# A change to a kernel

A Trainium2 kernel in Tile. Each change is traced through the code before it is run; then its result is given, and at the end why.

## The inputs

From the reference program:

~~~python
D_MODEL = 1024
BATCH = 1
SEQ = 256
DEPTH = 2
N_HEADS = 8
N_KV_HEADS = 2
HEAD_DIM = 64
ATTN_WIDTH = N_HEADS * HEAD_DIM
KV_WIDTH = N_KV_HEADS * HEAD_DIM
WINDOW = 128
ROT_DIM = HEAD_DIM // 4
ROPE_THETA = 500000.0
HGRN_HEADS = 4
HGRN_HEAD_DIM = 128
HGRN_WIDTH = HGRN_HEADS * HGRN_HEAD_DIM
CHUNK = 64
NORM_EPS = 1e-6
MASK_VALUE = -1e30
SPLITS = (ATTN_WIDTH, KV_WIDTH, KV_WIDTH, ATTN_WIDTH,
          HGRN_WIDTH, HGRN_WIDTH, HGRN_WIDTH, HGRN_WIDTH,
          D_MODEL, D_MODEL)
IN_WIDTH = 2 * ATTN_WIDTH + 2 * KV_WIDTH + 4 * HGRN_WIDTH + 2 * D_MODEL
DEPTH_2 = 1
N_ATT_HEADS = 8
ATT_WIDTH = N_ATT_HEADS * HEAD_DIM
Q_BLOCK = 128
CONV_WIDTH = 512
CONV_K = 3
N_GROUPS = 4
EXPERTS_PER_GROUP = 4
N_EXPERTS = N_GROUPS * EXPERTS_PER_GROUP
TOP_K_IN_GROUP = 2
D_EXPERT = 256
PLE_DIM = 256
EPS = 1e-6
NEG_INF = -1e30
PROJ_SIZES = (ATT_WIDTH, ATT_WIDTH, ATT_WIDTH, N_ATT_HEADS,
              CONV_WIDTH, CONV_WIDTH, CONV_WIDTH, D_MODEL, D_MODEL)
def setup_inputs(seed=0):
    out = dict(first_inputs(seed))
    for name, value in second_inputs(seed + 1).items():
        if name != "x":
            out[name + "_2"] = value
    return out
def setup_inputs(seed=0):
    import zlib
    import numpy as np
    out = dict(_drawn_inputs(seed))
    spreads = {}
    factors = {'attn_sinks': 8.0,
     'lb_logits': 6.515,
     'q_norm_g_2': 3.968,
     'k_norm_g_2': 4.785,
     'b_rg_2': 3.176,
     'b_re_2': 21.435,
     'ple_norm_g_2': 6.364}
    for name, (base, spread) in spreads.items():
        noise = np.random.default_rng([zlib.crc32(name.encode()), seed]).standard_normal(out[name].shape)
        drawn = base * np.exp(spread * noise) if base else spread * noise
        out[name] = __import__('jax').numpy.asarray(drawn.astype(out[name].dtype))
    for name, factor in factors.items():
        out[name] = (out[name] * factor).astype(out[name].dtype)
    return out
~~~

## The kernel

This version passes the check below. Parts that the changes do not touch are left out, as marked.

~~~python
from contextlib import ExitStack, contextmanager
from collections import deque
import numpy as np
import concourse.bass as bass
import concourse.tile as tile
from concourse import mybir
F32 = mybir.dt.float32
F32R = mybir.dt.float32r
I32 = mybir.dt.int32
AF = mybir.ActivationFunctionType
OP = mybir.AluOpType
AX = mybir.AxisListType
PSUM = bass.MemoryType.PSUM
# ... lines 14 to 20 left out
NG, EG = 4, 4
NE = NG * EG
NP = NE // 2
CAP = 64
ENGINES = (mybir.EngineType.PE, mybir.EngineType.DVE, mybir.EngineType.Activation, mybir.EngineType.Pool, mybir.EngineType.SP)
def constants():
    i = np.arange(128)
    a, b = i[:, None], i[None, :]
    cols, at = [], {}
    def put(name, arr):
        arr = np.asarray(arr, np.float32).reshape(128, -1)
        at[name] = (sum(c.shape[1] for c in cols), arr.shape[1])
        cols.append(arr)
    put("ident", a == b)
# ... lines 35 to 38 left out
    put("ones", np.ones((128, 128)))
# ... lines 40 to 68 left out
def lay_out(w_in, w_up_attn, w_up_hgrn, w_out, w_in_2, w_out_att_2, w_out_conv_2, w_o_2,
# ... lines 70 to 101 left out
    for q in range(NP + 1):
        if q < NP:
# ... lines 104 to 123 left out
def build(tc, h, units, at, n_keep, out):
    nc = tc.nc
    es = ExitStack()
    with es:
        g = Ctx()
        g.nc, g.tc, g.h, g.at = nc, tc, h, at
        g.off = 0
        g.wp = es.enter_context(tc.tile_pool(name="weights", bufs=1))
        g.keep = es.enter_context(tc.tile_pool(name="keep", bufs=1))
        g.acc = es.enter_context(tc.tile_pool(name="acc", bufs=4, space=PSUM))
        g.sm = es.enter_context(tc.tile_pool(name="sm", bufs=4, space=PSUM))
        g.units = units
        g.mid = es.enter_context(tc.tile_pool(name="mid", bufs=1))
        g.nt4 = 27
        start(g, n_keep)
        with tc.tile_pool(name="first", bufs=1) as pool:
            g.p = pool
            last = second_mix(g, *first_block(g))
        with tc.tile_pool(name="moe", bufs=1, reuse_waits="tile") as pool:
            g.p = pool
            ple_out(g, out, moe(g, last))
def bcast(ap, n=128):
    return bass.AP(tensor=ap.tensor, offset=ap.offset, ap=[[0, n]] + [list(x) for x in ap.ap])
class Stream:
    RAW = 3
    def __init__(self, g):
        self.g = g
        self.loaded = self.split = self.taken = 0
        self.raw, self.half = {}, {}
# ... lines 153 to 155 left out
        self.bufs, self.slack = 9, 0
# ... lines 157 to 165 left out
        self.room, self.spare = deque(), {"raw": 0, "t4": 0}
    def give(self, *kinds):
        g = self.g
        self.room.extend(kinds)
        while self.room and (self.order or self.early):
            kind = self.room.popleft()
            i = (self.early if kind == "t8" else self.order).popleft()
            tag, off, w = g.units[i]
            src = g.h["w_all"][off:off + 128 * w].rearrange("(p c) -> p c", p=128)
            h = w // 2
            if kind == "t4":
                self.pieces[i] = [t4(g, "wx", F32, (128, 1040))[:, :h] for _ in range(2)]
                for c, t in enumerate(self.pieces[i]):
                    self.queue(t, src[:, c * h:(c + 1) * h])
            else:
                if kind == "t8":
                    t = t8(g, "wx8", F32, (128, 2048))
                else:
                    t = g.wp.tile([128, 2080], F32, tag="raw", name="raw", bufs=3)
                self.queue(t[:, :w], src)
                self.pieces[i] = t[:, :h], t[:, h:w]
            self.kinds[i] = kind
        if not self.order:
            self.loaded = max(self.loaded, self.plain1)
    def queue(self, out, src):
        with self.g.tc.issue_after(self.issued.ins) if self.issued is not None else ExitStack():
# ... lines 192 to 197 left out
    def refill(self):
        done = [i for i in sorted(self.kinds) if i < self.used]
        self.give(*(k for k in map(self.kinds.pop, done) if k != "t8"))
        if self.loaded >= self.plain1:
# ... lines 202 to 208 left out
            if self.behind:
                self.prepare(2 * self.plain1 + min(self.spare["t4"], 2 * self.spare["raw"], self.cap))
    def after(self, *ins):
        self.behind = [i.ins for i in ins]
# ... lines 213 to 216 left out
            t = g.wp.tile([128, 2080], F32, tag="raw", name="raw", bufs=3)
# ... lines 218 to 226 left out
    def prepare(self, upto):
        g = self.g
        while self.split < min(upto, self.limit, self.low + self.bufs):
# ... lines 230 to 234 left out
            hi = t4(g, "whi", F32R, (128, 1040))
            lo = t4(g, "wlo", F32R, (128, 1040))
            with ahead(g, -10), ExitStack() as es:
                for ins in self.behind:
                    es.enter_context(g.tc.issue_after(ins))
                a = g.nc.scalar.copy(hi[:, :w], raw)
                b = g.nc.vector.tensor_sub(lo[:, :w], raw, hi[:, :w].bitcast(F32))
            self.last = a, b
            self.half[i] = (hi, lo, w)
# ... lines 244 to 249 left out
    def take(self, tag, n):
# ... lines 251 to 254 left out
        hi, lo, w = self.half[i]
        v = lambda t: t[:, :w].rearrange("p (k c) -> p k c", c=n)
        return i, v(hi), v(lo)
    def free(self, i):
        self.done.add(i)
        del self.half[i]
# ... lines 261 to 270 left out
class Act:
    def __init__(self, hi, lo, have=()):
        self.hi, self.lo, self.have = hi, lo, set(have)
class Filler:
# ... lines 275 to 283 left out
    def fill_now(self, n):
        done = 0
        while done < n and self.q:
            try:
# ... lines 288 to 290 left out
                self.g.st.pump()
# ... lines 292 to 301 left out
def mm3(g, out, wl, wr, first, last):
# ... lines 303 to 306 left out
    nc.tensor.matmul(out, al, bh, start=False, stop=last)
def rows_job(g, specs, act, n, nk=KT, per=None, tile_first=False):
    hT, lT = act.hi, act.lo
    per = per or max(1, min(1024 // n, nk // 2))
    nh = nk // per
    def part(t, ps, j, hi, lo):
        s = slice(t * 128, (t + 1) * 128)
        for k in range(per):
            kk = j * per + k
            mm3(g, ps[:, :n], (hT[:, kk, s], lT[:, kk, s]), (hi[:, k], lo[:, k]), kk == 0, kk == nk - 1)
    if tile_first:
        held = {}
        for t in range(2):
            for tag, evac in specs:
                ps = g.acc.tile([128, 512], F32, tag="acc", name="acc")
                for j in range(nh):
                    while t not in act.have:
                        yield WAIT
                    if t == 0:
                        held[tag, j] = g.st.take(tag, n)
                    i, hi, lo = held[tag, j]
                    part(t, ps, j, hi, lo)
                    if t:
                        g.st.free(i)
# ... lines 331 to 334 left out
    else:
        for tag, evac in specs:
# ... lines 337 to 339 left out
            for jj in range(0, nh, 2):
                held = {}
                for t in range(2):
                    for j in range(jj, min(jj + 2, nh)):
                        if t == 0:
                            held[j] = g.st.take(tag, n)
                        i, hi, lo = held[j]
                        part(t, ps[t], j, hi, lo)
                        if t:
                            g.st.free(i)
# ... lines 350 to 353 left out
def cols_job(g, tag, act, ncol, evac, nk=KT):
# ... lines 355 to 358 left out
    hT, lT = act.hi, act.lo
    for c in range(ncol // 128):
        if c % 2 == 0:
            ps = g.acc.tile([128, 2, 256], F32, tag="acc", name="acc")
        if c * 128 % w == 0:
            i, hi, lo = g.st.take(tag, w)
        o = c * 128 % w
        for k in range(nk):
            s = slice(o, o + 128)
            mm3(g, ps[:, c % 2], (hi[:, k, s], lo[:, k, s]), (hT[:, k], lT[:, k]),
# ... lines 369 to 371 left out
        if (c + 1) * 128 % w == 0:
            g.st.free(i)
# ... lines 374 to 377 left out
def start(g, n_keep):
    nc, h = g.nc, g.h
    g.st = Stream(g)
# ... lines 381 to 383 left out
    o, n = g.at["ident"]
    nc.sync.dma_start(out=g.x[0], in_=h["x"][0, 0:128, :])
    nc.scalar.dma_start(out=g.const[:, o:o + n], in_=h["const"][:, o:o + n])
    def c(name, n=0):
        o, k = g.at[name]
        return g.const[:, o:o + (n or k)]
    g.c = c
    g.half = g.keep.tile([128, 8], F32, name="half")
    nc.vector.memset(g.half, -0.5)
    g.zero = t4(g, "zero")[:, 0]
    nc.gpsimd.memset(g.zero, 0.0)
    warm_up(g, 6)
def warm_up(g, n):
    ps = g.sm.tile([128, 512], F32, tag="s", name="warm")
    for i in range(n):
        g.nc.tensor.matmul(ps[:, 0:256], g.zero[:, 0:128], g.zero, start=True, stop=True)
def rsqrt_mean(g, out, ss, n, scale=1.0, eps=EPS):
    nc = g.nc
    nc.vector.tensor_scalar(out, ss, scale / n, eps * scale, op0=OP.mult, op1=OP.add)
    nc.gpsimd.tensor_tensor(out, out, g.half[:, :out.shape[-1]], op=OP.pow)
class MeanRoot:
# ... lines 405 to 407 left out
    def half(self, c):
        s = slice(c * 512, (c + 1) * 512)
        self.g.nc.scalar.activation(self.scr[:, s], self.x[:, s], AF.Square, accum_out=self.ss[:, c:c + 1])
    def end(self):
        g, ss = self.g, self.ss
        r = g.p.tile([128, 1], F32, tag="rs", name="rs", bufs=2)
# ... lines 414 to 416 left out
def norm_scale(g, x, wb, h, r, behind=None):
    nc = g.nc
    with g.tc.issue_after(behind.ins) if behind is not None else ExitStack():
        for c in range(2):
            s = slice(c * 512, (c + 1) * 512)
            nc.vector.scalar_tensor_tensor(h[:, s], x[:, s], r, wb[:, s], op0=OP.mult, op1=OP.mult)
def double_norm(g, x, wf, wb):
    nc = g.nc
    y, h = t4(g, "y", shape=(128, DM)), t4(g, "h", shape=(128, DM))
    m = MeanRoot(g, x, h)
    ss = g.p.tile([128, 2], F32, tag="ss2", name="ss2")
    for c in range(2):
        s = slice(c * 512, (c + 1) * 512)
        m.half(c)
# ... lines 431 to 439 left out
    for c in range(2):
        s = slice(c * 512, (c + 1) * 512)
        nc.vector.scalar_tensor_tensor(h[:, s], y[:, s], q, wb[:, s], op0=OP.mult, op1=OP.mult)
        nc.scalar.activation(x[:, s], y[:, s], AF.Copy, scale=r)
    return h
def split_to(g, hi, lo, src):
    return g.nc.scalar.copy(hi, src), g.nc.vector.tensor_sub(lo, src, hi.bitcast(F32))
def transpose_split(g, src, dst, t, b0, nb):
    nc = g.nc
    s = slice(t * 128, (t + 1) * 128)
    for b in range(b0, nb, 4):
        ps = g.sm.tile([128, 4, 128], F32, tag="s", name="tr")
        for k in range(4):
            nc.tensor.transpose(ps[:, k], src[:, (b + k) * 128:(b + k + 1) * 128], g.c("ident"))
        last = split_to(g, dst.hi[:, b:b + 4, s], dst.lo[:, b:b + 4, s], ps)
    if nb == dst.hi.shape[1]:
        dst.have.add(t)
    return last
def normed(g, wb, hT, before):
# ... lines 459 to 461 left out
    def squares(t):
        h[t] = t4(g, "h", shape=(128, DM))
        mr[t] = MeanRoot(g, g.x[t], h[t])
        for c in range(2):
            mr[t].half(c)
    def rest(t, fill, behind=None):
        norm_scale(g, g.x[t], wb, h[t], mr[t].end(), behind)
        for b in (0, 4):
            if fill:
                fl.fill((4 if b else 6) if t else 3)
            last = transpose_split(g, h[t], hT, t, b, b + 4)
        return last
    if before is None:
        for t in range(2):
            squares(t)
        last = rest(0, False)
        warm_up(g, 3)
        g.st.after(*last)
        g.st.prepare(1)
        g.st.after()
        return rest(1, False, last[1])
    for t in range(2):
# ... lines 484 to 486 left out
        last = rest(t, True)
    return last
def load_row(g, tag, src, n=DM):
    t = g.p.tile([128, n], F32, tag=tag, name=tag, bufs=g.nwb if tag == "wb" else 1)
    g.nc.sync.dma_start(out=t, in_=bcast(src))
    return t
def first_setup(g):
    nc, h, p = g.nc, g.h, g.p
    n = g.at["ident"][1]
# ... lines 496 to 502 left out
def rope_tables(g):
# ... lines 504 to 507 left out
    half = np.arange(8, dtype=np.float32)
    for i, f in enumerate(np.power(np.float32(500000.0), -half * np.float32(2.0 / 16)).astype(np.float32)):
# ... lines 510 to 533 left out
def t4(g, name, dt=F32, shape=(128, 4, 256)):
    return g.mid.tile(list(shape), dt, tag="t4", name=name, bufs=g.nt4)
class Pair:
    def __init__(self, g, name, dt=F32):
        self.lazy = Lazy(lambda: t4(g, name, dt, (128, 2, 512)))
# ... lines 539 to 541 left out
    return g.mid.tile(list(shape), dt, tag="t8", name=name, bufs=4)
# ... lines 543 to 545 left out
def first_block(g):
    nc, h, p, fl = g.nc, g.h, g.p, g.fl
    g.nt2, g.nwb = 4, 2
    wb = load_row(g, "wb", h["norm_w"][0])
    nc.sync.dma_start(out=g.x[1], in_=h["x"][0, 128:256, :])
    last = None
    for l in range(2):
        last = first_layer(g, l, wb, last)
        wb = load_row(g, "wb", h["norm_w"][1] if l == 0 else h["final_norm_w"])
    return last, wb
# ... lines 556 to 569 left out
def spread_bound(g):
    nc = g.nc
    both = Pair(g, "lb")
    ps = g.sm.tile([128, 4, 128], F32, tag="s", name="lbp")
    for a in range(4):
        nc.tensor.matmul(ps[:, a], g.c("ident")[0:4, a:a + 1].to_broadcast([4, 128]), g.lbr, start=True, stop=True)
    ps = ps.rearrange("p a d -> p (a d)")
    nc.scalar.copy(both[0], ps)
    nc.vector.tensor_scalar(both[1], ps, -1.0, 1.0, op0=OP.mult, op1=OP.add)
    return both[0], both[1]
def first_layer(g, l, wb, last):
# ... lines 581 to 585 left out
    qh = Lazy(lambda: t4(g, "qhT"))
# ... lines 587 to 596 left out
    def evac_i(t, ps):
        nc.scalar.copy(v[t], ps)
# ... lines 599 to 603 left out
    def evac_kv(t, ps):
        va[t] = p.tile([128, 128], F32, tag="va", name="va", bufs=2)
        nc.scalar.copy(qk[t][:, 8:10, :], ps[:, 0:128].rearrange("p (g d) -> p g d", g=2))
        nc.scalar.copy(va[t], ps[:, 128:256])
# ... lines 608 to 612 left out
    zT = Lazy(lambda: t4(g, "zT"))
# ... lines 614 to 635 left out
    end = normed(g, wb, hT, last)
    if l == 0:
        with g.tc.issue_after(end[0].ins), g.tc.issue_after(end[1].ins):
# ... lines 639 to 643 left out
    g.st.bufs, g.st.slack = 6, 1
    bT.hi, bT.lo = t4(g, "bTh", F32R), t4(g, "bTl", F32R)
# ... lines 646 to 650 left out
    g.st.bufs, g.st.slack = 8, 0
# ... lines 652 to 659 left out
        g.nc.vector.scalar_tensor_tensor(s, s, 1.0, ps, op0=OP.add, op1=OP.mult)
    return f
def merge(g, aT, gate):
    nc, fl = g.nc, g.fl
    g.mT = Act(t8(g, "mTh", F32R), t8(g, "mTl", F32R))
    def evac_a(c, ps):
        s, m = gate_of(gate, "a", c), gate_of(gate, "b", c)
        nc.vector.scalar_tensor_tensor(s, s, 1.0, ps, op0=OP.add, op1=OP.mult)
        nc.vector.tensor_add(m, m, s)
        hi, lo = (x[:, 2 * c:2 * c + 2] for x in (g.mT.hi, g.mT.lo))
        nc.scalar.activation(hi, m, AF.Copy, scale=0.5)
        nc.vector.scalar_tensor_tensor(lo, m, 0.5, hi.bitcast(F32), op0=OP.mult, op1=OP.subtract)
    fl.add(cols_job(g, "upa", aT, 1024, evac_a, nk=4))
    fl.all()
def out_job(g, tag, order, held):
    nc = g.nc
    hT, lT = g.mT.hi, g.mT.lo
    for c, ts in order:
        ps = {t: g.acc.tile([128, 512], F32, tag="acc", name="acc") for t in ts}
        for j in range(4):
            for t in ts:
                if (c, j) not in held:
                    held[c, j] = [g.st.take(tag, 512), 0]
                i, hi, lo = held[c, j][0]
                s = slice(t * 128, (t + 1) * 128)
                for k in range(2):
                    kk = 2 * j + k
                    mm3(g, ps[t], (hT[:, kk, s], lT[:, kk, s]), (hi[:, k], lo[:, k]), kk == 0, kk == KT - 1)
                held[c, j][1] += 1
                if held[c, j][1] == 2:
                    g.st.free(i)
# ... lines 691 to 694 left out
def project_out(g, tag, mixed=False):
    held = {}
    g.st.bufs, g.st.slack = 9, 0
    g.fl.all()
    if mixed:
        first, last = [(0, (0, 1)), (1, (0,))], [(1, (1,))]
    else:
        first, last = [(0, (0,)), (1, (0,))], [(0, (1,)), (1, (1,))]
    g.fl.add(out_job(g, tag, first, held))
    g.fl.all()
    return g.fl.add(out_job(g, tag, last, held))
def hgrn(g, l, f, kin, qh, v, gs, bT, jg):
# ... lines 707 to 710 left out
    for src, dst, name in ((f, F, "fTp"), (kin, K, "kTp")):
        for t in range(2):
            ps = g.sm.tile([128, 4, 128], F32, tag="s", name=name)
            for a in range(4):
                nc.tensor.transpose(ps[:, a], src[t][:, a * 128:(a + 1) * 128], g.c("ident"))
            nc.scalar.copy(dst[:, :, t * 128:(t + 1) * 128], ps)
    nc.vector.tensor_mul(Q, qh, F)
    fl.fill(3)
    for t in range(2):
        ts = slice(t * 128, (t + 1) * 128)
        ps = g.sm.tile([128, 4, 128], F32, tag="s", name="sc")
        for a in range(4):
            nc.tensor.matmul(ps[:, a], K[:, a, ts], qh[:, a, ts], start=True, stop=True)
        nc.vector.tensor_mul(A[:, 4 * t:4 * t + 4], ps, g.c("ident").unsqueeze(1).to_broadcast([128, 4, 128]))
# ... lines 725 to 727 left out
    t_all, at = t2(g, "T"), 0
    T2 = t2(g, "T2", shape=(128, 4, 128))
    for i, w in enumerate(LEVELS):
        ps = g.sm.tile([128, 8, 64], F32, tag="s", name="sc")
# ... lines 732 to 754 left out
    ps = g.sm.tile([128, 8, 64], F32, tag="s", name="sc")
# ... lines 756 to 759 left out
    nc.scalar.copy(A[0:64, :, 64:128], ps[0:64])
    for x, d in ((K[:, :, 0:64], T[:, :, 1:2]), (Q[:, :, 192:256], T[:, :, 2:3])):
        nc.vector.tensor_mul(x, x, d.to_broadcast([128, 4, 64]))
    ps = g.sm.tile([128, 4, 128], F32, tag="s", name="kdp")
    for a in range(4):
        nc.tensor.transpose(ps[:, a], K[:, a, 0:128], g.c("ident"))
    kd = t2(g, "kd", shape=(128, 4, 128))
    nc.scalar.copy(kd, ps)
    fl.fill(2)
    vt = [v[t].rearrange("p (a d) -> p a d", d=128) for t in range(2)]
    ps = g.sm.tile([128, 4, 128], F32, tag="s", name="U")
# ... lines 771 to 773 left out
    nc.scalar.copy(S, ps)
    pso = []
    for t in range(2):
        ps = g.sm.tile([128, 4, 128], F32, tag="s", name="o")
# ... lines 778 to 785 left out
    for t in range(2):
# ... lines 787 to 789 left out
        nc.vector.tensor_reduce(r, o, op=OP.add, axis=AX.X)
# ... lines 791 to 796 left out
def attention(g, l, qk, va, zT, jz):
    nc, p, fl = g.nc, g.p, g.fl
    qT = t4(g, "qT")
    kT = p.tile([128, 256], F32, tag="kTa", name="kTa")
    psk = g.sm.tile([128, 256], F32, tag="s", name="kTp")
    for t in range(2):
# ... lines 803 to 811 left out
        flat = qk[t].rearrange("p h d -> p (h d)")
        ps = g.sm.tile([128, 4, 128], F32, tag="s", name="qTp")
        for j in range(4):
            nc.tensor.transpose(ps[:, j], flat[:, j * 128:(j + 1) * 128], g.c("ident"))
        nc.tensor.transpose(psk[:, t * 128:(t + 1) * 128], flat[:, 512:640], g.c("ident"))
        nc.scalar.copy(qT[:, :, t * 128:(t + 1) * 128], ps)
        nc.scalar.copy(kT[:, t * 128:(t + 1) * 128], psk[:, t * 128:(t + 1) * 128])
    aT = Act(t4(g, "aTh", F32R), t4(g, "aTl", F32R), (0, 1))
    sink = g.sinks[l]
    for t in range(2):
# ... lines 822 to 826 left out
        def add_mask(out, ps, nh, hs):
# ... lines 828 to 830 left out
        ps = g.sm.tile([128, 4, 128], F32, tag="s", name="aTp")
# ... lines 832 to 839 left out
        split_to(g, aT.hi[:, :, ts], aT.lo[:, :, ts], a)
    return aT
def probabilities(g, steps, nk, dots, add_mask, sink=None):
    nc, p, fl = g.nc, g.p, g.fl
    n = nk * 128
    P = t8(g, "P", shape=(128, 8, n)) if nk > 1 else t4(g, "P", shape=(128, 8, n))
    m = p.tile([128, 3, 8], F32, tag="m", name="m", bufs=2)
    nh = 4 // nk
    for j0 in range(0, 4, nh):
        ps = [g.sm.tile([128, nh, n], F32, tag="s", name="S") for _ in range(2)]
        for j in range(nh):
            for half in range(2):
                dots(ps[half][:, j], j0 + j, half)
        for half in range(2):
            hs = slice(4 * half + j0, 4 * half + j0 + nh)
            add_mask(P[:, hs], ps[half], nh, hs)
            nc.vector.tensor_reduce(m[:, 0, hs], P[:, hs], op=OP.max, axis=AX.X)
# ... lines 857 to 866 left out
    for half in range(2):
        hs = slice(4 * half, 4 * half + 4)
        if sink is not None:
            nc.vector.tensor_add(m[:, 2, hs], m[:, 1, hs], m[:, 2, hs])
        nc.vector.reciprocal(m[:, 1, hs], m[:, 2, hs])
        for j in range(4 * half, 4 * half + 4):
            nc.vector.tensor_scalar(P[:, j], P[:, j], m[:, 1, j:j + 1], None, op0=OP.mult)
        fl.fill(steps[1 + half])
        PT.append(t4(g, "PT", shape=(128, nk, 4, 128)))
        for b in range(nk):
            ps = g.sm.tile([128, 4, 128], F32, tag="s", name="PTp")
            for j in range(4):
                nc.tensor.transpose(ps[:, j], P[:, 4 * half + j, b * 128:(b + 1) * 128], g.c("ident"))
            nc.scalar.copy(PT[half][:, b], ps)
    fl.fill(1)
    return PT
def second_mix(g, last, wf):
    nc, h, p, fl = g.nc, g.h, g.p, g.fl
    wb = load_row(g, "wb", h["attn_norm_g_2"][0])
# ... lines 886 to 897 left out
    def evac_norm(store, scale):
        def f(t, ps):
# ... lines 900 to 903 left out
            nc.vector.tensor_reduce(r, s, op=OP.add, axis=AX.X)
# ... lines 905 to 907 left out
    def evac_v(c):
        def f(t, ps):
            if c == 0:
                nc.scalar.copy(v[t][:, 0:260], ps[:, 0:260])
                return
            nc.scalar.copy(v[t][:, 260:512], ps[:, 0:252])
# ... lines 914 to 922 left out
    cc_, y_ = Lazy(lambda: t4(g, "cc")), Lazy(lambda: t4(g, "y"))
    def evac_cc(c, ps):
        nc.scalar.copy(cc_()[:, 2 * c:2 * c + 2], ps)
    def evac_cu(c, ps):
        cc, y = cc_(), y_()
        if c == 0:
            u_.append(t4(g, "u", shape=(128, 4, 258)))
# ... lines 930 to 937 left out
    def evac_cb(c, ps):
        s, y = slice(2 * c, 2 * c + 2), y_()
        if c == 0:
            cT.hi, cT.lo = t4(g, "cTh", F32R), t4(g, "cTl", F32R)
        nc.vector.tensor_mul(y[:, s], y[:, s], ps)
        split_to(g, cT.hi[:, s], cT.lo[:, s], y[:, s])
# ... lines 944 to 957 left out
    for t in range(2):
        if t:
            fl.until(last)
        hh = double_norm(g, g.x[t], wf, wb)
# ... lines 962 to 965 left out
    g.st.bufs, g.st.slack = 6, 1
    qT, kT = t4(g, "qT2"), t4(g, "kT2")
    L = [t4(g, "L", shape=(128, 2, 4, 128)) for _ in range(2)]
    for t, (sign, tri) in enumerate(((1.0, "lstrict"), (-1.0, "uincl"))):
        for half in range(2):
            nc.vector.scalar_tensor_tensor(
                L[t][:, half], g.c(tri).unsqueeze(1).to_broadcast([128, 4, 128]), sign,
                lf[:, t].rearrange("p (j s) -> p s j", s=2)[:, half].unsqueeze(2).to_broadcast([128, 4, 128]),
                op0=OP.mult, op1=OP.mult)
    for t in range(2):
        ts = slice(t * 128, (t + 1) * 128)
        for src, dst in ((qn[t], qT), (kn[t], kT)):
            ps = g.sm.tile([128, 4, 128], F32, tag="s", name="qT2p")
            for j in range(4):
                nc.tensor.transpose(ps[:, j], src[:, j * 128:(j + 1) * 128], g.c("ident"))
            if dst is qT:
                nc.scalar.activation(dst[:, :, ts], ps, AF.Copy, scale=gq[:, 0:1])
            else:
                nc.scalar.copy(dst[:, :, ts], ps)
        fl.fill(1)
    yT = Act(t4(g, "yTh", F32R), t4(g, "yTl", F32R), (0, 1))
    B = t8(g, "B", shape=(128, 2, 8, 128))
    X = [t4(g, "X", shape=(128, 8, 128)), B[:, 1]]
    band = g.c("neg_band")[:, 128:256].unsqueeze(1).to_broadcast([128, 4, 128])
    for t in range(2):
        for half in range(2):
            hs = slice(4 * half, 4 * half + 4)
            ps = g.sm.tile([128, 4, 128], F32, tag="s", name="cum")
            nc.tensor.matmul(ps, g.c("ones"), L[t][:, half], start=True, stop=True)
            nc.vector.tensor_add(X[t][:, hs], ps, band)
            if t == 0:
                nc.scalar.copy(B[:, 0, hs], ps)
    for t in range(2):
        nk = t + 1
        ts = slice(t * 128, (t + 1) * 128)
        def dots(ps, j, hg):
            hs = slice(hg * 64, hg * 64 + 64)
            nc.tensor.matmul(ps, qT[hs, j, ts], kT[hs, j, :nk * 128], start=True, stop=True)
        def add_mask(out, ps, nh, hs):
            if t:
                bias = B[:, :, hs].rearrange("p b h s -> p h b s")
                out, ps = (x.rearrange("p h (b s) -> p h b s", b=2) for x in (out, ps))
            else:
                bias = X[0][:, hs]
            nc.vector.tensor_add(out, ps, bias)
        PT = probabilities(g, ((4, 3, 3), (4, 3, 1))[t], nk, dots, add_mask)
        ps = g.sm.tile([128, 4, 128], F32, tag="s", name="yTp")
        for j in range(4):
            for b in range(nk):
                for hg in range(2):
                    a = 2 * j + hg
                    nc.tensor.matmul(ps[hg * 64:hg * 64 + 64, j], v[b][:, a * 64:(a + 1) * 64], PT[hg][:, b, j],
                                     start=(j == 0 and b == 0), stop=(j == 3 and b == nk - 1), skip_group_check=True)
        split_to(g, yT.hi[:, :, ts], yT.lo[:, :, ts], ps)
    g.st.bufs, g.st.slack = 8, 0
    fl.all()
    merge(g, yT, gate)
    return project_out(g, "out", True)
def moe(g, last):
    nc, h, p, fl, tc = g.nc, g.h, g.p, g.fl, g.tc
    g.nwb = 1
    wb = load_row(g, "wb", h["ffn_norm_g_2"][0])
    wr = p.tile([128, KT, 20], F32, name="wr")
    nc.sync.dma_start(out=wr, in_=h["w_route"].rearrange("p (k c) -> p k c", c=20))
    br = p.tile([128, 20], F32, name="br")
    nc.sync.dma_start(out=br[:, 0:4], in_=bcast(h["b_rg_2"][0]))
    nc.sync.dma_start(out=br[:, 4:20], in_=bcast(h["b_re_2"][0]))
    pt = p.tile([128, 2, 256], F32, tag="sig", name="pt", bufs=3)
    nc.sync.dma_start(out=pt, in_=h["p_2"][0, 0].rearrange("(t p) d -> p t d", p=128))
    pT = [p.tile([128, 2, 256], F32R, tag="sig", name=n, bufs=3) for n in ("pTh", "pTl")]
    ps = g.sm.tile([128, 2, 256], F32, tag="s", name="pTp")
    for t in range(2):
        for k in range(2):
            nc.tensor.transpose(ps[:, k, t * 128:(t + 1) * 128], pt[:, t, k * 128:(k + 1) * 128], g.c("ident"))
    split_to(g, pT[0], pT[1], ps)
    ple = g.ple = []
    def ple_job():
        held = [g.st.take("ple", 1024) for _ in range(2)]
        for t in range(2):
            ple.append(t4(g, f"ple{t}", shape=(128, DM)))
            s = slice(t * 128, (t + 1) * 128)
            for c in range(2):
                cs = slice(c * 512, (c + 1) * 512)
                ps = g.acc.tile([128, 512], F32, tag="acc", name="acc")
                for k, (_, hi, lo) in enumerate(held):
                    mm3(g, ps, (pT[0][:, k, s], pT[1][:, k, s]), (hi[:, 0, cs], lo[:, 0, cs]), k == 0, k == 1)
                nc.scalar.activation(ple[t][:, cs], ps, AF.Copy, scale=0.5)
                yield
        for i, _, _ in held:
            g.st.free(i)
    def small(name, shape, dt=F32):
        return p.tile([128] + list(shape), dt, name=name)
    g.st.bufs, g.st.slack = 10, 0
    prio = g.c("prio")
    hh, hl, xw, rs, D = [], [], [], [], []
    h2T = t8(g, "h2T")
    psr = g.sm.tile([128, 2, 20], F32, tag="s", name="psr")
# ... lines 1063 to 1068 stand in the diff
        hh.append(t4(g, f"hh{t}", F32R, (128, DM)))
        hl.append(t4(g, f"hl{t}", F32R, (128, DM)))
        D.append(t4(g, f"D{t}", F32R, (128, NE, CAP)))
    flat = lambda a: a.rearrange("p g e -> p (g e)")
    def route(t, b):
        c = slice(b * 512, (b + 1) * 512)
        ts = slice(t * 128, (t + 1) * 128)
        nc.vector.tensor_mul(xw[t][:, c], g.x[t][:, c], wb[:, c])
        ps = g.sm.tile([128, 4, 128], F32, tag="s", name="tr")
        for k in range(4):
            nc.tensor.transpose(ps[:, k], xw[t][:, (4 * b + k) * 128:(4 * b + k + 1) * 128], g.c("ident"))
        ins = nc.scalar.copy(h2T[:, 4 * b:4 * b + 4, ts], ps)
        for k in range(4 * b, 4 * b + 4):
            nc.tensor.matmul(psr[:, t], h2T[:, k, ts], wr[:, k], start=False, stop=(k == KT - 1), skip_group_check=True)
        return ins
    def choose(t):
        nc.vector.scalar_tensor_tensor(lg[:, t], psr[:, t], rs[t], br, op0=OP.mult, op1=OP.add)
        lt, m, kt = lg[:, t, 0:4], gm[:, t:t + 1], kg[:, t]
        le = lg[:, t, 4:20].rearrange("p (g e) -> p g e", e=4)
        lj = le.unsqueeze(2).to_broadcast([128, 4, 4, 4])
        li = le.unsqueeze(3).to_broadcast([128, 4, 4, 4])
        beat, tie = small(f"beat{t}", (4, 4, 4)), small(f"tie{t}", (4, 4, 4))
        nc.vector.tensor_reduce(m, lt, op=OP.max, axis=AX.X)
        nc.vector.tensor_tensor(tie, lj, li, op=OP.is_equal)
        nc.vector.tensor_scalar(gd[:, t], lt, m, None, op0=OP.subtract)
        nc.vector.tensor_tensor(beat, lj, li, op=OP.is_gt)
        nc.vector.scalar_tensor_tensor(kt, gd[:, t], 0.0, prio, op0=OP.is_equal, op1=OP.mult)
        nc.vector.tensor_mul(tie.rearrange("p g i j -> p g (i j)"), tie.rearrange("p g i j -> p g (i j)"),
                             g.c("before").unsqueeze(1).to_broadcast([128, 4, 16]))
        nc.vector.tensor_reduce(m, kt, op=OP.max, axis=AX.X)
        nc.vector.tensor_add(beat, beat, tie)
        nc.vector.tensor_scalar(oh[:, t], kt, m, None, op0=OP.is_equal)
        nc.vector.tensor_reduce(rank[:, t], beat, op=OP.add, axis=AX.X)
        chosen = nc.vector.scalar_tensor_tensor(sel[:, t], rank[:, t], 2.0, oh[:, t].unsqueeze(2).to_broadcast([128, 4, 4]),
                                       op0=OP.is_lt, op1=OP.mult)
        if t == 0:
            nc.tensor.matmul(psp[:, 0], g.c("ustrict"), flat(sel[:, 0]), start=True, stop=True)
            nc.tensor.matmul(psp[:, 1], g.c("ones"), flat(sel[:, 0]), start=True, stop=False)
        else:
            nc.tensor.matmul(psp[:, 1], g.c("ustrict"), flat(sel[:, 1]), start=False, stop=True)
        nc.vector.scalar_tensor_tensor(place[:, t], psp[:, t], 1.0, flat(sel[:, t]), op0=OP.add, op1=OP.mult)
        for i in range(2):
            e = slice(8 * i, 8 * i + 8)
            c = slice(512 * i, 512 * i + 512)
            with tc.issue_after(chosen.ins):
                lo = nc.vector.scalar_tensor_tensor(hl[t][:, c], xw[t][:, c], rs[t], hh[t][:, c].bitcast(F32),
                                                    op0=OP.mult, op1=OP.subtract)
            with tc.issue_after(lo.ins):
                chosen = nc.vector.tensor_tensor(D[t][:, e], place[:, t, e].unsqueeze(2).to_broadcast([128, 8, CAP]),
                                                 g.c("iota").unsqueeze(1).to_broadcast([128, 8, CAP]), op=OP.is_equal)
    def combine(t):
        le = lg[:, t, 4:20].rearrange("p (g e) -> p g e", e=4)
        m4, d, s4, ge = small(f"m4{t}", (4,)), small(f"d{t}", (4, 4)), small(f"s4{t}", (4,)), small(f"ge{t}", (4,))
        ex = lambda a: a.unsqueeze(2).to_broadcast([128, 4, 4])
        nc.scalar.activation(ge, gd[:, t], AF.Exp, accum_out=gsum[:, t:t + 1])
        nc.vector.tensor_reduce(m4, le, op=OP.max, axis=AX.X)
        nc.vector.tensor_sub(d, le, ex(m4))
        nc.scalar.activation(d, d, AF.Exp)
        nc.vector.scalar_tensor_tensor(d, rank[:, t], 2.0, d, op0=OP.is_lt, op1=OP.mult)
        nc.vector.tensor_reduce(s4, d, op=OP.add, axis=AX.X)
        nc.vector.tensor_scalar(s4, s4, gsum[:, t:t + 1], None, op0=OP.mult)
# ... lines 1130 to 1135 stand in the diff
        if b == 0:
            mr.append(MeanRoot(g, g.x[t], hh[t]))
        mr[t].half(b)
        return route(t, b)
    def end(t, moved):
        rs.append(mr[t].end())
        with tc.issue_after(moved.ins):
            for c in range(2):
                c2 = slice(c * 512, c * 512 + 512)
                nc.scalar.activation(hh[t][:, c2], xw[t][:, c2], AF.Copy, scale=rs[t])
        choose(t)
        combine(t)
    with ahead(g, -20):
        begin(0, 0)
        begin(1, 0)
        moved = begin(0, 1)
        fl.fill(2)
        end(0, moved)
        fl.until(last)
        fl.add(ple_job())
# ... lines 1156 to 1165 stand in the diff
    def gather(i, k, t, j):
        ks = slice(k * 128, (k + 1) * 128)
        if t == 0 and j == 0:
            held[k] = g.acc.tile([128, 512], F32, tag="acc", name="acc")
        nc.tensor.matmul(held[k], (hh, hl)[j][t][:, ks], slots[t][:, i * 512:(i + 1) * 512],
                         start=(t == 0 and j == 0), stop=(t == 1 and j == 1))
# ... lines 1172 to 1206 stand in the diff
            hid[q] = g.sm.tile([128, 512], F32, tag="s", name="au")
        w = [g.st.plain("gu", 512) for _ in range(2)]
        for k in range(4):
# ... lines 1210 to 1219 stand in the diff
        nc.scalar.activation(a, ps[:, 0:256], AF.Silu)
        nc.vector.scalar_tensor_tensor(a, a, cs[:, q:q + 1], ps[:, 256:512], op0=OP.mult, op1=OP.mult)
        hid[q] = a
    def turn(q):
        ps = g.sm.tile([128, 2, 128], F32, tag="s", name="hTp")
        for k in range(2):
            nc.tensor.transpose(ps[:, k], hid[q][:, k * 128:(k + 1) * 128], g.c("ident"))
        hid[q] = p.tile([128, 2, 128], F32, tag="hidT", name="hidT", bufs=2)
        nc.scalar.copy(hid[q], ps)
    def down(q):
        hT = hid.pop(q)
        w = [g.st.plain("down", 1024) for _ in range(2)]
        y[q] = t4(g, "yh", F32R, (128, DM)), t4(g, "yl", F32R, (128, DM))
        for c in range(2):
            c2 = slice(c * 512, (c + 1) * 512)
            ps = g.sm.tile([128, 512], F32, tag="s", name="y")
            for k in range(2):
                for i in range(2):
                    nc.tensor.matmul(ps[64 * i:64 * i + 64], hT[:, k, 64 * i:64 * i + 64], w[i][k][:, 0, c2],
                                     start=(k == 0), stop=(k == 1), skip_group_check=True)
            last = split_to(g, y[q][0][:, c2], y[q][1][:, c2], ps)
        if q > NP - 4:
            g.st.after(*last)
            g.st.cap = (2, 4, 6)[q - NP + 3]
        g.st.refill()
    def scatter(q, t, cs=(0, 1)):
        if not acc:
            acc.extend([g.acc.tile([128, 512], F32, tag="acc", name="acc") for _ in range(2)] for _ in range(2))
        ts = slice(t * 128, (t + 1) * 128)
        for c in cs:
            c2 = slice(c * 512, (c + 1) * 512)
            for i in range(2):
                nc.tensor.matmul(acc[t][c], DT[:, q, ts], y[q][i][:, c2],
                                 start=(q == 0 and i == 0), stop=(q == NP - 1 and i == 1))
    def finish(t, c):
        if t:
            scatter(NP - 2, t, (c,))
        scatter(NP - 1, t, (c,))
# ... lines 1258 to 1273 stand in the diff
            gate_up(q + 1, 0)
        turn(q)
        if q + 1 < NP:
            gate_up(q + 1, 1)
            product(q + 1)
        if q:
            for t in range(2 if q < NP - 1 else 1):
                scatter(q - 1, t)
        down(q)
    return finish
def overflow(g, cnti, wb, rs, place, comb):
    nc, h, p, tc = g.nc, g.h, g.p, g.tc
    first = [i for i, u in enumerate(g.units) if u[0] == "gu"]
    second = [i for i, u in enumerate(g.units) if u[0] == "down"]
    n = nc.values_load(cnti[0:1, 0:1], min_val=0, max_val=SEQ)
    with tc.If(n > CAP, label="past"):
        hT = [t4(g, "ohT") for _ in range(2)]
        cw = []
        for t in range(2):
            ts = slice(t * 128, (t + 1) * 128)
            xw = t4(g, "oxw", shape=(128, DM))
            nc.vector.tensor_mul(xw, g.x[t], wb)
            for b in range(2):
                ps = g.sm.tile([128, 4, 128], F32, tag="s", name="otr")
                for k in range(4):
                    nc.tensor.transpose(ps[:, k], xw[:, (4 * b + k) * 128:(4 * b + k + 1) * 128], g.c("ident"))
                nc.scalar.copy(hT[b][:, :, ts], ps)
            w = p.tile([128, NE], F32, tag="ocw", name="ocw", bufs=2)
            nc.vector.scalar_tensor_tensor(w, place[:, t], CAP + 0.5, comb[:, t].rearrange("p g e -> p (g e)"),
                                           op0=OP.is_gt, op1=OP.mult)
            nc.vector.tensor_scalar(w, w, rs[t], None, op0=OP.mult)
            cw.append(w)
        def weights(u, s):
            _, off, w = g.units[u]
            raw = p.tile([128, 512], F32, tag="sig", name="oraw", bufs=3)
            src = h["w_all"][off:off + 128 * w].rearrange("(p c) -> p c", p=128)
            nc.sync.dma_start(out=raw, in_=src[:, s * 512:(s + 1) * 512])
            return raw
        for e in range(NE):
            q, i = divmod(e, 2)
            au = [g.sm.tile([128, 512], F32, tag="s", name="oau") for _ in range(2)]
            for k in range(KT):
                w = weights(first[4 * q + 2 * (k // 4) + i], k % 4)
                for t in range(2):
                    nc.tensor.matmul(au[t], hT[k // 4][:, k % 4, t * 128:(t + 1) * 128], w, start=(k == 0), stop=(k == KT - 1))
            aT = []
            both = p.tile([128, 2, 256], F32, tag="sig", name="oa", bufs=3)
            for t in range(2):
                a = both[:, t]
                nc.scalar.activation(a, au[t][:, 0:256], AF.Silu, scale=rs[t])
                nc.vector.scalar_tensor_tensor(a, a, cw[t][:, e:e + 1], au[t][:, 256:512], op0=OP.mult, op1=OP.mult)
                ps = g.sm.tile([128, 2, 128], F32, tag="s", name="oaTp")
                for k in range(2):
                    nc.tensor.transpose(ps[:, k], a[:, k * 128:(k + 1) * 128], g.c("ident"))
                aT.append(p.tile([128, 2, 128], F32, tag="hidT", name="oaT", bufs=2))
                nc.scalar.copy(aT[t], ps)
            for c in range(2):
                c2 = slice(c * 512, (c + 1) * 512)
                ps = [g.sm.tile([128, 512], F32, tag="s", name="oy") for _ in range(2)]
                for k in range(2):
                    w = weights(second[e], 2 * k + c)
                    for t in range(2):
                        nc.tensor.matmul(ps[t], aT[t][:, k], w, start=(k == 0), stop=(k == 1))
                for t in range(2):
                    nc.vector.tensor_add(g.x[t][:, c2], g.x[t][:, c2], ps[t])
def ple_out(g, out, finish):
    nc, h, p = g.nc, g.h, g.p
    hT = t8(g, "h3h", F32R), t8(g, "h3l", F32R)
    rs, held = [], {}
    for t in range(2):
        ts = slice(t * 128, (t + 1) * 128)
        xw = t4(g, "xw3", shape=(128, DM))
        with ahead(g, 100):
            for b in range(2):
                c = slice(b * 512, (b + 1) * 512)
                finish(t, b)
                nc.vector.tensor_mul(xw[:, c], g.x[t][:, c], g.wb[:, c])
                ps = g.sm.tile([128, 4, 128], F32, tag="s", name="tr")
                for k in range(4):
                    nc.tensor.transpose(ps[:, k], xw[:, (4 * b + k) * 128:(4 * b + k + 1) * 128], g.c("ident"))
                last = split_to(g, hT[0][:, 4 * b:4 * b + 4, ts], hT[1][:, 4 * b:4 * b + 4, ts], ps)
            g.st.after(*last)
            mr = MeanRoot(g, g.x[t], xw, 4.0)
            for c in range(2):
                mr.half(c)
            rs.append(mr.end())
        for c in range(2):
            n = 256 if t and c else 512
            ps = [g.acc.tile([128, 512], F32, tag="acc", name="acc") for _ in range(512 // n)]
            for j in range(4):
                if t == 0:
                    held[c, j] = g.st.take("pg", 512)
            for q in range(512 // n):
                for j in range(4):
                    _, hi, lo = held[c, j]
                    for k in range(2):
                        kk = 2 * j + k
                        qs = slice(q * n, (q + 1) * n)
                        mm3(g, ps[q][:, :n], (hT[0][:, kk, ts], hT[1][:, kk, ts]), (hi[:, k, qs], lo[:, k, qs]),
                            kk == 0, kk == KT - 1)
                s = p.tile([128, 512], F32, tag="sig", name="sig", bufs=3)
                c2 = slice(c * 512 + q * n, c * 512 + (q + 1) * n)
                nc.scalar.activation(s[:, :n], ps[q][:, :n], AF.Tanh, scale=rs[t])
# ... lines 1377 to 1386 left out
    const, at, n_keep = constants()
# ... lines 1388 to 1398 left out
    arrays, units, at, n_keep = host_arrays(inputs)
# ... lines 1400 to 1407 left out
~~~

## The check

Each version is built for the chip and then run in the instruction-level simulator with its race detector on. The run must end, and the outputs must be finite and agree with the reference within bounds. A version can fail by a data race, a semaphore race, a deadlock, NaN or inf, wrong values, a read of memory that it has not written, or a refusal by the build. The simulator fills memory that was never written with NaN and refuses most reads of bytes that still belong to an earlier tile. Tile gives a tile its slot at its first write; tiles of one tag take their slots in the order in which the code first writes them, while other ready work may be reordered; a deadlock over slots is found when the kernel is built.

## Change 1, to the kernel above

~~~diff
--- before.py
+++ after.py
@@ -1063,6 +1063,7 @@
     psp = g.sm.tile([128, 3, NE], F32, tag="s", name="psp")
     lg, oh, gd = (small(n, s) for n, s in (("lg", (2, 20)), ("oh", (2, 4)), ("gd", (2, 4))))
     gm, kg, gsum, comb = small("gm", (2,)), small("kg", (2, 4)), small("gsum", (2,)), small("comb", (2, 4, 4))
+    combs = small("combs", (2, NE, 2), F32R)
     rank, sel, place = small("rank", (2, 4, 4)), small("sel", (2, 4, 4)), small("place", (2, NE))
     for t in range(2):
         xw.append(t4(g, f"xw{t}", shape=(128, DM)))
@@ -1130,6 +1131,9 @@
         nc.vector.reciprocal(s4, s4)
         nc.vector.tensor_mul(s4, s4, oh[:, t])
         nc.vector.tensor_mul(comb[:, t], d, ex(s4))
+        hi, lo = (combs[:, t, :, i] for i in range(2))
+        nc.vector.tensor_copy(hi, flat(comb[:, t]))
+        nc.vector.tensor_sub(lo, flat(comb[:, t]), hi.bitcast(F32))
     mr = []
     nc.tensor.matmul(psr.rearrange("p t c -> p (t c)"), g.c("ident"), g.c("zeros", 40), start=True, stop=True)
     def begin(t, b):
@@ -1156,10 +1160,14 @@
         g.st.prepare(g.st.limit)
         g.st.give("t4", "t4", "raw", "t4", "t4", "raw", "t4", "t4", "t8")
         end(1, begin(1, 1))
+    for t in range(2):
+        nc.tensor.matmul(psp[:, 2], g.c("ones"), flat(sel[:, t]), start=(t == 0), stop=(t == 1))
     fl.all()
     g.st.give("t8", "t4", "t4", "raw", "t4")
     cnt = small("cnt", (1,))
     cnti = small("cnti", (1,), I32)
+    nc.vector.tensor_reduce(cnt, psp[:, 2], op=OP.max, axis=AX.X)
+    nc.vector.tensor_copy(cnti, cnt)
     hs = [[t8(g, f"hs{i}", F32, (128, 4, 512)) for _ in range(2)] for i in range(2)]
     slots = [d.rearrange("p e s -> p (e s)") for d in D]
     held = {}
@@ -1172,35 +1180,21 @@
         if t and j:
             copy = nc.vector.tensor_copy if k % 2 else nc.scalar.copy
             copy(hs[i][k // 4][:, k % 4], held[k])
+    cs = small("cs", (NP,))
+    DT = small("DT", (NP, 256), F32R)
+    def turn_slots(t, b):
+        ps = g.sm.tile([128, 4, 128], F32, tag="s", name="DTp")
+        for q in range(4):
+            o = (4 * b + q) * 128
+            nc.tensor.transpose(ps[:, q], slots[t][:, o:o + 128].bitcast(F32), g.c("ident"))
+        nc.scalar.copy(DT[:, 4 * b:4 * b + 4, t * 128:(t + 1) * 128], ps)
     for t, j in ((0, 0), (0, 1), (1, 0), (1, 1)):
         for k in range(4):
             gather(0, k, t, j)
     for k in range(4, KT):
         for t, j in ((0, 0), (0, 1), (1, 0), (1, 1)):
             gather(0, k, t, j)
-    cs = small("cs", (NP,))
-    DT = small("DT", (NP, 256), F32R)
-    def turn_slots(t):
-        for b in range(2):
-            ps = g.sm.tile([128, 4, 128], F32, tag="s", name="DTp")
-            for q in range(4):
-                o = (4 * b + q) * 128
-                nc.tensor.transpose(ps[:, q], slots[t][:, o:o + 128].bitcast(F32), g.c("ident"))
-            nc.scalar.copy(DT[:, 4 * b:4 * b + 4, t * 128:(t + 1) * 128], ps)
-    def to_slots():
-        for t in range(2):
-            nc.tensor.matmul(psp[:, 2], g.c("ones"), flat(sel[:, t]), start=(t == 0), stop=(t == 1))
-        nc.vector.tensor_reduce(cnt, psp[:, 2], op=OP.max, axis=AX.X)
-        nc.vector.tensor_copy(cnti, cnt)
-        psc = g.sm.tile([128, NP, 2], F32, tag="s", name="psc")
-        for q in range(NP):
-            for t in range(2):
-                nc.tensor.matmul(psc[:, q], slots[t][:, q * 128:(q + 1) * 128].bitcast(F32),
-                                 flat(comb[:, t])[:, 2 * q:2 * q + 2], start=(t == 0), stop=(t == 1))
-        for i in range(2):
-            r = slice(64 * i, 64 * i + 64)
-            nc.vector.tensor_copy(cs[r], psc[r, :, i])
-        turn_slots(1)
+        turn_slots(k // 2 - 2, k % 2)
     acc, hid, y = [], {}, {}
     def gate_up(q, j):
         if j == 0:
@@ -1210,10 +1204,9 @@
             kk = 4 * j + k
             for i in range(2):
                 half, o = divmod(2 * q + i, 8)
-                last = nc.tensor.matmul(hid[q][64 * i:64 * i + 64], hs[half][kk // 4][:, kk % 4, o * 64:(o + 1) * 64],
+                nc.tensor.matmul(hid[q][64 * i:64 * i + 64], hs[half][kk // 4][:, kk % 4, o * 64:(o + 1) * 64],
                                  w[i][k // 2][:, k % 2], start=(kk == 0), stop=(kk == KT - 1), skip_group_check=True)
         g.st.refill()
-        return last
     def product(q):
         ps = hid[q]
         a = p.tile([128, 256], F32, tag="hid", name="hid", bufs=2)
@@ -1258,16 +1251,21 @@
         c2 = slice(c * 512, (c + 1) * 512)
         nc.vector.tensor_add(g.x[t][:, c2], g.x[t][:, c2], acc[t][c])
     tc.mark_branch_hint_location("past", "LikelyTaken", engines=list(ENGINES))
-    turn_slots(0)
-    with tc.issue_after(gate_up(0, 0).ins):
-        to_slots()
+    gate_up(0, 0)
+    psc = g.sm.tile([128, NP, 4], F32, tag="s", name="psc")
     for k in range(KT):
         for t, j in ((0, 0), (0, 1), (1, 0), (1, 1)):
             gather(1, k, t, j)
+        for t in range(2):
+            nc.tensor.matmul(psc[:, k], slots[t][:, k * 128:(k + 1) * 128], combs[:, t, 2 * k:2 * k + 2],
+                             start=(t == 0), stop=(t == 1))
+    for i in range(2):
+        r = slice(64 * i, 64 * i + 64)
+        nc.vector.tensor_reduce(cs[r], psc[r, :, 2 * i:2 * i + 2], op=OP.add, axis=AX.X)
+    g.st.give("t4", "t4")
     gate_up(0, 1)
+    overflow(g, cnti, wb, rs, place, comb)
     product(0)
-    overflow(g, cnti, wb, rs, place, comb)
-    g.st.give("t4", "t4")
     g.wb = load_row(g, "wb", h["ple_norm_g_2"][0])
     for q in range(NP):
         if q + 1 < NP:
~~~

### Trace

1. Hunks in order.
- `combs`: new SBUF tile in `g.p`, F32R, (2, NE, 2), 256 bytes per partition.
- `combine`: two VectorE writes into `combs[:, t, :, 0]` and `[..., 1]`.
- The `psp[:, 2]` matmuls and the `cnt`/`cnti` writes move up, to just after `end(1, ...)`.
- `cs` and `DT` move up. `turn_slots(t, b)` now does one half per call, inside the k = 4..7 gather loop.
- `to_slots` goes, with its fp32 `psc` and the `issue_after` around its call. `gate_up` returns nothing.
- A new `psc` (NP, 4) is filled with F32R matmuls between the `gather(1, ...)` calls, and `tensor_reduce` makes `cs`.
- `g.st.give("t4", "t4")` moves ahead of `gate_up(0, 1)` and `overflow`; `overflow` moves ahead of `product(0)`.

2. `combs`. `hi, lo = (combs[:, t, :, i] for i in range(2))` gives two [128, 16] views with a step of two elements. `tensor_copy(hi, flat(comb[:, t]))` rounds, then `tensor_sub(lo, flat(...), hi.bitcast(F32))` stores the remainder. This is the split that `split_to` does. `comb[:, t]` is written on the line before. All is SBUF to SBUF on VectorE with equal shapes. Both t run inside `end(t)`, so 2 x 16 x 2 elements are all written before the first read of `combs`.

3. `psp[:, 2]`. Column 1 accumulates over two calls: `choose(0)` has `start=True, stop=False`, `choose(1)` has `start=False`. The page on PSUM in the Trainium skill says that a starting matmul clears the written bits over the whole bank. Could the new `start=(t == 0)` land between them, since it only needs `sel[:, 0]`? Then `place[:, 1]` would lose the count of the first 128 tokens. In code order it stands after `choose(1)`, whose `place[:, t]` line reads `psp[:, 1]` on VectorE. Tile serializes same-bank pairs of two engines within one tensor, so the new PE write must follow that VectorE read, which itself follows the closing matmul. The removed `issue_after` was not what kept this order. The bit clearing leaves data alone, and columns 0 and 1 have no reader after that. The question closes on the `place` line.

4. `cnt` reduces `psp[:, 2]`, [128, 16], after the t = 1 matmul. `cnt` and `cnti` are created just above. Both are ready long before `values_load(cnti...)`. `psp` is released earlier than before, which only helps tag "s".

5. `turn_slots(k // 2 - 2, k % 2)`: k = 4 gives (0, 0), 5 gives (0, 1), 6 gives (1, 0), 7 gives (1, 1). `DT[:, 4b:4b+4, t*128:(t+1)*128]` is thus covered fully, by ScalarE copies of four transposes into one `DTp` bank. `DT` and `cs` are defined above. `scatter` reads `DT` only in the final loop and, called by `finish`, after it. Each `DTp` slot is released by its copy, so the four slots of `sm` suffice.

6. `psc` arithmetic. For k = 0 the stationary operand is `slots[t][:, 0:128]`: rows 0-63 are slots of expert 0, rows 64-127 of expert 1. The moving operand `combs[:, t, 0:2]` is [128, 2, 2], four contiguous values: expert 0 hi, lo, expert 1 hi, lo. For i = 1, `psc[64:128, :, 2:4]` sums hi and lo of expert 1. k = 3 takes experts 6 and 7; k = 7 takes 14 and 15, the last. KT = NP = 8, so `psc[:, 0:8]` is covered. `cs[r]` is [64, 8] against a reduced [64, 8, 2]. The start partitions are 0 and 64 on both sides.

7. `psc` legality. Both operands are F32R: `D` was created F32R and served already as moving operand in `gather`; `combs` was rounded by its writers. D holds zeros and ones, so hi + lo keeps the value nearly at fp32. The output has four fp32 columns per k, in one bank of 8 x 4 x 4 = 128 bytes. The output AP is [128, 4] while the moving AP is [128, 2, 2]; the counts agree at four, and the Trainium skill does not say that the dimensions must match. This stays a small residual doubt.

8. `psc` groups. For each k the t = 0 start and the t = 1 stop follow each other on the PE with only gathers into other tiles in front and behind. A later k's start clears bits in the bank, but the earlier groups are closed. The skill says that matmuls start and complete in program order. The VectorE reads come after k = 7 through the tile's dependency.

9. PSUM slots. At `gather(1)` tag "s" holds `hid[0]` and `psc`, two of four. In code order `hid[0]` is still live during `overflow`, because `product(0)` now follows. `overflow` needs `au` twice and one `oaTp`: 1 + 2 + 1 = 4, exactly the limit. The second `oaTp` waits for the first one's `nc.scalar.copy(aT[t], ps)` or for `au[0]`, both able to proceed. The `oy` pair comes after `au` is read: 1 + 2 = 3. `psc` is freed by the `cs` reduces, which do not wait on anything in `overflow`. No cycle there.

10. t4 slots, 27 (`g.nt4 = 27`). Does the earlier `give` leave room for `overflow`? A "t4" kind takes two tiles. The gives inside and after the routing block have 6 and 3 such kinds: 18 tiles. With `ple0`, `ple1` that is 20. `xw` is dead after `choose(1)`; `hh`, `hl` and `D` are dead after the `gather(1)` and `psc` loop. The new give adds 4: 24. `overflow` holds `ohT` twice and one `oxw` at a time (the second waits for the transposes of the first): 24 + 3 = 27. It fits exactly. `refill` in `gate_up(0, 1)` gives back only kinds it popped, so the count stays. Some Stream lines are left out; the sum rests on the printed ones.

11. Order of those first writes. Three of the give's four loads wait on the release of `hh`, `hl` and `D`, which needs `gather(1)` and `psc`. `gather(1)` itself needs two t8 slots freed by `gate_up(0, 0)`, which stands earlier. Weights for `gate_up(0, 1)` were queued by earlier gives, so no load that it needs sits behind the new give. The loop is open.

12. `product(0)` after `overflow`: it reads `hid[0]` and `cs`, untouched by `overflow`, which writes only `g.x`, its own tiles, and tags "sig", "hidT", "ocw". Tag "hid" is first written in `product(0)`; "hidT" tiles of `overflow` are released inside it. `comb` and `place` are still read there and remain live. Nothing uses the return value that `gate_up` lost.

13. Weighing. No wrong index, missing writer or unordered pair was found. The riskiest new access is the early `start=True` on `psp[:, 2]`, closed by the VectorE read of `psp[:, t]` in the `place` line. The tightest resource is t4, at 27 of 27, so a deadlock found at build would be the likeliest failure, followed by a refusal over the four-column F32R matmul. The forecast is a pass.

Verdict before the run: it passes the check (chance of passing: 77 in 100).

### Result

The version deadlocked.

~~~text
DeadlockException: Deadlock detected!
Tile wb_7550 (needed by I-7551, InstDMACopy from kernel.py::491) is waiting for a slot of tag 'wb' (without tag= or offset=, a tile's tag is its name) of pool 'moe' (bufs=1); all of that tag's slots are held by wb_5857.
Tile oxw_6345 (needed by I-6342, BassTileConditionalBlock from kernel.py::1287) is waiting for a slot of tag 't4' of pool 'mid' (bufs=27); only 24 of that tag's slots are held (by ple0_6091, ple1_6108, wx_6015, wx_6016, wx_6019, wx_6020, wx_6025, wx_6026, wx_6029, wx_6030, wx_6127, wx_6128, wx_6131, wx_6132, wx_6137, wx_6138, wx_6304, wx_6305, wx_6308, wx_6309, wx_6320, wx_6321, wx_6324, wx_6325), but this control-flow block can't start until as many are free as its body uses.
Tile raw_7561 (needed by I-7562, InstDMACopy from kernel.py::192) is waiting for a slot of tag 'raw' (without tag= or offset=, a tile's tag is its name) of pool 'weights' (bufs=3); all of that tag's slots are held by raw_6013, raw_6023, raw_6135.
If the tiles on a line above must be live at the same time, raise bufs= for their tag or give some of them another tag.
  line 1402, in kernel: with tile.TileContext(nc) as tc:
~~~

## Trying a fix

The t4 line is decisive: the conditional block of `overflow` waits with 24 of 27 slots held, so three are free. Those 24 are `ple0`, `ple1` and 22 `wx` tiles, four of which come from the `give("t4", "t4")` that the change moved ahead of `overflow`. The body makes two `ohT` and, one per `t`, two `oxw`: four tiles. Step 10 counted one `oxw` at a time, but the block starts only when all that its body uses are free. Before the change 20 + 4 fitted; now 24 + 4 = 28. The `wb` and `raw` lines follow: `wb_5857` is read in the block, and the readers of the held `raw` tiles, in later `gate_up` calls, write PSUM tiles of tag "s" that come after the block's own in that tag. A repair must save one t4 slot. One `oxw` shared by both passes does so and keeps the early loads.

~~~diff
--- before.py
+++ after.py
@@ -1288,7 +1288,7 @@
         hT = [t4(g, "ohT") for _ in range(2)]
         cw = []
+        xw = t4(g, "oxw", shape=(128, DM))
         for t in range(2):
             ts = slice(t * 128, (t + 1) * 128)
-            xw = t4(g, "oxw", shape=(128, DM))
             nc.vector.tensor_mul(xw, g.x[t], wb)
             for b in range(2):
~~~

The body now uses three t4 tiles, and 24 + 3 = 27 fits exactly. Tile makes the second `tensor_mul` into `xw` wait for the first pass's transposes, so no value changes. The remaining risk is tag "s": if the block wants all four slots, `hid[0]` must go first, but `product(0)` needs nothing from the block and can be scheduled ahead of it. The F32R `psc` matmul has not run yet either. A pass is likelier. Chance of passing: 79 in 100.

The patched version passed the check.

The run confirms that, with the early loads kept, the block finds its slots once both passes share one `oxw`; the patched version was not run on a chip. The total of 24 stands in the message; how the `wx` tiles divide among the gives rests in part on lines of `Stream` that are left out. The patch cures the fault and leaves the change whole. It gives up any overlap of the second `tensor_mul` with the first pass's transposes. Moving `g.st.give("t4", "t4")` back behind `overflow` would also free slots, but lose the early loads.

## Why change 1 failed

The rule that decides the case comes from the message: a conditional block can't start until as many slots of a tag are free as its body uses. The readers of the held `wx` tiles, in `gate_up` and `down`, stand behind `overflow` and write PSUM tiles of tag "s" that come after the block's own in that tag, so none of those slots can come free while it waits. Before the change the give stood after the block; by the count of step 10 that left seven slots for it, against the four that its body uses.

On a chip. The build stops while the instructions are being ordered, so no program exists and nothing reaches a chip.

The trace in hindsight. Step 10 reached the place and the right number held, then went wrong at "one `oxw` at a time (the second waits for the transposes of the first)". It assumed that reuse of the first `oxw`'s slot by the second inside the block lowers the number of slots that must be free before the block can start. With a single `oxw` tile its sum becomes true, and the patched version passed on it. Step 10 rightly kept the count through `gate_up(0, 1)`.

Step 9 made the same assumption for tag "s": it counted slot by slot inside the block, with `hid[0]` held. The message does not name that tag, so the run does not show how many of its slots the block needs.

Step 11 tested the new give against `gather(1)`, `psc` and the two `gate_up(0, ...)` calls only. It did not ask what releases the `wx` tiles if the block cannot start. Step 13 named t4 as the tightest resource yet forecast a pass on that fit.

To carry over. For each tag that the body of a Tile conditional block uses, count the slots held until after the block by tiles that the body does not use, prefetches included, and require the rest to cover the slots that the body uses, at block entry. Do not credit reuse between the body's separate tiles as long as the tag has a slot for each; a tag with more tiles in the body than slots, such as "sig" here, must reuse them.
